# A change to a kernel

A Trainium2 kernel in raw Bass. Each change is traced through the code before it is run; then its result is given, and at the end why.

## The inputs

From the reference program:

~~~python
D_MODEL = 1024
BATCH = 1
SEQ = 256
DEPTH = 2
DEC_BATCH = 8
DEC_SEQ = 8
PAST_LEN = 2048
PAGE_SIZE = 128
MIX_WIDTH = D_MODEL
A_WIDTH = MIX_WIDTH // 2
B_WIDTH = MIX_WIDTH - A_WIDTH
CHUNK_A = 128
A_HEADS = 4
A_HEAD_DIM = A_WIDTH // A_HEADS
B_EXPAND = 128
B_HEADS = B_WIDTH // B_EXPAND
B_DK = B_EXPAND
B_DV = B_WIDTH // B_HEADS
B_QK = B_HEADS * B_DK
CHUNK_B = 64
IN_COLS = 2 * A_WIDTH + 2 * B_QK + 2 * B_WIDTH
SPLITS = [A_WIDTH, 2 * A_WIDTH, 2 * A_WIDTH + B_QK, 2 * A_WIDTH + 2 * B_QK, 2 * A_WIDTH + 2 * B_QK + B_WIDTH]
D_FF = 2816
N_EXPERTS = 8
TOP_K = 2
N_DENSE = (DEPTH + 1) // 2
N_MOE = DEPTH // 2
ALPHA = (2.0 * DEPTH) ** 0.25
BETA = (8.0 * DEPTH) ** -0.25
LN_EPS = 1e-5
RMS_EPS = 1e-6
kernel_name = "hymba_gmlp_hgrn2_deepnorm_adaln_moe_step"
_drawn_inputs = setup_inputs
def setup_inputs(seed: int = 0) -> dict:
    key = jax.random.key(seed)
    ks = jax.random.split(key, 32)
    def nrm(k, shape, scale):
        return jax.random.normal(k, shape, jnp.float32) * scale
    d = D_MODEL
    gate_offset = jnp.concatenate([jnp.zeros((2 * d,), jnp.float32), jnp.ones((d,), jnp.float32),
                                   jnp.zeros((2 * d,), jnp.float32), jnp.ones((d,), jnp.float32)])
    return {
        'x_prompt': nrm(ks[0], (BATCH, SEQ, d), 1.0),
        'x_sample': nrm(ks[1], (DEC_BATCH, DEC_SEQ, d), 1.0),
        'state_hgrn': nrm(ks[2], (DEPTH, DEC_BATCH, B_HEADS, B_DK, B_DV), 0.5),
        'c_prompt': nrm(ks[3], (BATCH, d), 1.0),
        'c_sample': nrm(ks[4], (DEC_BATCH, d), 1.0),
        'w_ada': nrm(ks[5], (DEPTH, d, 6 * d), 0.2 * d ** -0.5),
        'b_ada': nrm(ks[6], (DEPTH, 6 * d), 0.02) + gate_offset,
        'w_in': nrm(ks[7], (DEPTH, d, IN_COLS), d ** -0.5),
        'w_out': nrm(ks[8], (DEPTH, MIX_WIDTH, d), BETA * MIX_WIDTH ** -0.5),
        'a_ln_w': 1.0 + nrm(ks[9], (DEPTH, A_WIDTH), 0.02),
        'a_ln_b': nrm(ks[10], (DEPTH, A_WIDTH), 0.02),
        'a_ws': nrm(ks[11], (DEPTH, A_HEADS, CHUNK_A, CHUNK_A), CHUNK_A ** -0.5),
        'a_bs': 1.0 + nrm(ks[12], (DEPTH, A_HEADS, CHUNK_A), 0.02),
        'lb_logits': nrm(ks[13], (DEPTH, B_QK), 0.5),
        'b_norm_w': 1.0 + nrm(ks[14], (DEPTH, B_DV), 0.02),
        'ln1_w': 1.0 + nrm(ks[15], (DEPTH, d), 0.02),
        'ln1_b': nrm(ks[16], (DEPTH, d), 0.02),
        'ln2_w': 1.0 + nrm(ks[17], (DEPTH, d), 0.02),
        'ln2_b': nrm(ks[18], (DEPTH, d), 0.02),
        'w_ff_gate': nrm(ks[19], (N_DENSE, d, D_FF), d ** -0.5),
        'w_ff_up': nrm(ks[20], (N_DENSE, d, D_FF), d ** -0.5),
        'w_ff_down': nrm(ks[21], (N_DENSE, D_FF, d), BETA * D_FF ** -0.5),
        'w_router': nrm(ks[22], (N_MOE, d, N_EXPERTS), d ** -0.5),
        'e_gate': nrm(ks[23], (N_MOE, N_EXPERTS, d, D_FF), d ** -0.5),
        'e_up': nrm(ks[24], (N_MOE, N_EXPERTS, d, D_FF), d ** -0.5),
        'e_down': nrm(ks[25], (N_MOE, N_EXPERTS, D_FF, d), BETA * D_FF ** -0.5),
    }
def setup_inputs(seed=0):
    import zlib
    import numpy as np
    out = dict(_drawn_inputs(seed))
    spreads = {}
    factors = {'a_ln_w': 8.018, 'a_ln_b': 8.204, 'a_bs': 4.836, 'b_norm_w': 6.038}
    for name, (base, spread) in spreads.items():
        noise = np.random.default_rng([zlib.crc32(name.encode()), seed]).standard_normal(out[name].shape)
        drawn = base * np.exp(spread * noise) if base else spread * noise
        out[name] = __import__('jax').numpy.asarray(drawn.astype(out[name].dtype))
    for name, factor in factors.items():
        out[name] = (out[name] * factor).astype(out[name].dtype)
    return out
~~~

## The kernel

This version passes the check below. Parts that the changes do not touch are left out, as marked.

~~~python
from contextlib import ExitStack
import concourse.bass as bass
from concourse import mybir
ALU = mybir.AluOpType
ACT = mybir.ActivationFunctionType
AX = mybir.AxisListType
F32 = mybir.dt.float32
F32R = mybir.dt.float32r
I32 = mybir.dt.int32
P = 128
class Signal:
    def __init__(self, sem, per=1, base=0):
        self.sem, self.per, self.base = sem, per, base
    def at(self, turn, i=0):
        return turn * self.per + (self.base + i + 1)
def hybrid_trunk(nc, x_prompt, x_sample, state_hgrn, c_prompt, c_sample, w_ada, b_ada, w_in, w_out,
# ... lines 17 to 19 left out
    D = x_prompt.shape[2]
    TP = x_prompt.shape[1]
    NB, DS = x_sample.shape[0], x_sample.shape[1]
    TS = NB * DS
    T = TP + TS
    DEPTH = w_ada.shape[0]
    KD = D // P
    H = a_ws.shape[1]
    AW = H * P
# ... lines 29 to 32 left out
    NM = 6 * KD
    NC = 1 + NB
    TILES = [(0, P), (P, P), (TP, TS)]
    NT = len(TILES)
    VTILES = [(0, 0, P), (1, P, P), (2, TP, TS)]
    H2 = [(half, t) for half in range(2) for t in range(NT)]
    OUT_BANK = (0, 1, 2, 4, 6, 5)
    POOL_OUT = (0, 1)
    CW = 256
    SLOT = KD * CW
# ... lines 43 to 47 left out
    WIN_ORDER = [6, 7, 4, 5, 8, 9, 2, 3, 0, 1, 10, 11]
    ADA_A = 2 * KD * P // CW
    NADA = 6 * D // CW
    NWIN = len(WIN_ORDER)
    NWO = D // CW
    RAW, SPL = 4, 3
# ... lines 54 to 75 left out
    split_keys = [("win", 0, c) for c in WIN_ORDER] + [("wout", 0, c) for c in range(NWO)]
    split_keys += [(k, 0, c) for k, c in FFN_ORDER]
    split_keys += [("win", 1, c) for c in WIN_ORDER] + [("wout", 1, c) for c in range(NWO)]
    split_index = {key: i for i, key in enumerate(split_keys)}
# ... lines 80 to 94 stand in the diff
        n += cnt_
    assert n == NEARLY
    MOD_AT = 1 + min(w for (w, m), g in group_ada.items() if NADA - 1 in g)
    order = [("ada", i) for i in range(8)] + [("w", 0), ("w", 1), ("ada", 8)]
    order += [("w", 2), ("ada", 9), ("w", 3), ("ada", 10), ("ada", 11)]
    a = ADA_A + 4
    for w in range(NWIN - 2):
        n = sum(c for (v, _), c in GROUPS.items() if v == w + 2)
# ... lines 103 to 126 stand in the diff
        landed[key] = (s, 16 * times[s])
    RAW_USES = times[:RAW]
    MOE_RAW0 = ring
    assert NR % SPL == 0 and NR % RAW == 0 and all(w % CW == 0 for _, w in EB)
    with ExitStack() as ctx:
        def sb(name, shape, dt=F32, c=ctx):
            return c.enter_context(nc.sbuf_tensor(name, shape, dt))
        def signal(name, per=1, base=0):
            return Signal(ctx.enter_context(nc.semaphore(name)), per, base)
# ... lines 136 to 149 left out
        NV = NM + 4 * KD + H + 1
        vecT = sb("vecT", [P, DEPTH, NV])
        lbv = sb("lbv", [P, DEPTH, 2, H])
        lnA = sb("lnA", [P, DEPTH, 4 * KD])
        fold = sb("fold", [P, KD, NC])
        warm = sb("warm", [P, 1])
        modT = sb("modT", [P, NM, NC])
# ... lines 157 to 160 left out
        V_ADA, V_LN1W, V_LN1B, V_LN2W, V_LN2B = 0, NM, NM + KD, NM + 2 * KD, NM + 3 * KD
        V_LB, V_BN = NM + 4 * KD, NM + 4 * KD + H
        mixer = ExitStack()
        act_hi = sb("act_hi", [P, KD, T], F32R, c=mixer)
        act_lo = sb("act_lo", [P, KD, T], F32R, c=mixer)
# ... lines 166 to 181 stand in the diff
            with ExitStack() as cx:
                stack_r = sb("stack", [P, KD, 2 * TS], F32R, c=cx)
            lnwb = sb("lnwb", [P, 2, AW], c=c1)
# ... lines 185 to 191 left out
            vmv = sb("vmv", [P, NT, 4], c=c1)
            hmix = ze[:].rearrange("p a h t -> p (a h) t")
            D_, Z = ze[:, 0], ze[:, 1]
# ... lines 195 to 201 stand in the diff
            tok_hi = sb("tok_hi", [P, NT, D], F32R, c=c2)
            tok_lo = sb("tok_lo", [P, NT - 1, D], F32R, c=c2)
            with ExitStack() as cx:
                squares4 = sb("squares4", [P, (NT * NE * P - 4 * T)], c=cx)
                lnx = sb("lnx", [P, 4, T], c=cx)
            with ExitStack() as cx:
                ln_rows = sb("ln_rows", [P, 2, D], c=cx)
            G = sb("G", [P, NT, NE, P], F32R, c=c2)
            y_hi = sb("y_hi", [P, D], F32R, c=c2)
            y_lo = sb("y_lo", [P, D], F32R, c=c2)
# ... lines 212 to 217 stand in the diff
            wslot = sb("wslot", [P, NE], c=c2)
            cnt = sb("cnt", [P, 16], c=c2)
            before = sb("before", [P, P], c=c2)
# ... lines 221 to 231 left out
        with ExitStack() as c3:
            xtok = sb("xtok", [P, NT, D], c=c3)
# ... lines 234 to 243 left out
        banks = ctx.enter_context(nc.psum_tensor("bank", [P, 8, 512], F32))
        bank = [banks[:, i, :] for i in range(8)]
# ... lines 246 to 251 left out
        first_T = signal("first_T")
# ... lines 253 to 259 stand in the diff
        ada_row = signal("ada_row")
        ada_T = signal("ada_T")
        tok_sum = signal("tok_sum", 4)
        mod_read = signal("mod_read", 2)
# ... lines 264 to 269 left out
        h_lo = signal("h_lo", 8)
# ... lines 271 to 300 left out
        cv_out = signal("cv_out")
        ix_ready = signal("ix_ready", H)
        qs_zero = signal("qs_zero")
        ot_mm = signal("ot_mm", 2)
        qs_mm = signal("qs_mm", H)
        osq_ready = signal("osq_ready", NT)
        osum_ready = signal("osum_ready", 2)
        osd_ready = signal("osd_ready", 2)
        on_ready = signal("on_ready", NT)
        oT_mm = signal("oT_mm", NT)
# ... lines 311 to 317 left out
        mix_lo = signal("mix_lo", 1 + NT)
# ... lines 319 to 327 left out
        stat_act = signal("stat_act", 2 * 5)
# ... lines 329 to 377 left out
        f_sd = signal("f_sd")
# ... lines 379 to 385 stand in the diff
        QUARTER_SUMS, MEAN_SUMS, ROOT_ROWS = range(3)
        SUMS_COPIED, MEAN_SQUARED, ROOTED, MEAN_COPIED, ROOT_COPIED = range(5)
# ... lines 388 to 412 left out
            return tiled((e_gate if kind == "gate" else e_up)[0, e])[:, k0:k0 + nk, c0:c0 + w]
# ... lines 414 to 416 left out
        def moe_raw(i):
            return (MOE_RAW0 + i) % RAW
# ... lines 419 to 425 stand in the diff
                if old and old[0] == "ada":
# ... lines 427 to 433 stand in the diff
            for n in range(4):
                load(*loads[n])
            sp.dma_start(xtok[:, 0:2, :], x_prompt[0].rearrange("(t p) d -> p t d", p=P)).then_inc(x_in.sem, 16)
            sp.dma_start(xtok[0:TS, 2, :], x_sample.rearrange("b s d -> (b s) d")).then_inc(x_in.sem, 16)
            for l in range(DEPTH):
                for src, r0 in ((b_ada, V_ADA), (ln1_w, V_LN1W), (ln1_b, V_LN1B), (ln2_w, V_LN2W),
                                (ln2_b, V_LN2B), (lb_logits, V_LB), (b_norm_w, V_BN)):
                    n = src.shape[1] // P
                    sp.dma_start(vrow[r0:r0 + n, l, :], src[l].rearrange("(r p) -> r p", p=P)).then_inc(rows_in.sem, 16)
            sp.dma_start(w_rt[:], tiled(w_router[0])).then_inc(rows_in.sem, 16)
            for n in range(4, len(loads)):
                load(*loads[n])
            def expert_load(i, before_it):
# ... lines 447 to 453 stand in the diff
            def experts(rd):
                for i in range(RAW, NR + RAW):
                    expert_load(i % NR, rd * NR + (NSPLIT + i - RAW + 1))
            for i in range(RAW):
                expert_load(i, None)
            sp.wait_ge(rounds_ready.sem, 1)
# ... lines 460 to 462 left out
            for n, (half, t) in enumerate((half, t) for half in range(2) for t in range(NT)):
                t0, nt = TILES[t]
# ... lines 465 to 471 stand in the diff
        @block.gpsimd
        def _(pool):
            count = [0]
            def link(ins):
                count[0] += 1
                ins.then_inc(pool_link.sem, 1)
                pool.wait_ge(pool_link.sem, count[0])
# ... lines 479 to 514 left out
            for l in range(DEPTH):
                if l == 0:
# ... lines 517 to 522 stand in the diff
                if l:
                    state_in(0)
                    state_in(1)
                pool.memset(S[:], 0.0).then_inc(consts.sem, 1)
# ... lines 527 to 533 left out
                if l == 0:
                    pool.wait_ge(ada_used.sem, NEARLY)
# ... lines 536 to 542 left out
                pool.dma_start(chunkv_prompt[l, 0], vtok[:, 1, :]).then_inc(cv_out.sem, 16)
                pool.dma_start(chunkv_sample[l].rearrange("b s a -> (b s) a"), vtok[0:TS, 2, :]).then_inc(cv_out.sem, 16)
# ... lines 545 to 549 left out
            pool.wait_ge(sp_out.sem, 16 * DEPTH)
            pool.wait_ge(cv_out.sem, 32 * DEPTH)
            for h in range(H):
                pool.wait_ge(st_out[h].sem, 16 * DEPTH)
            pool.affine_select(out=before[:], in_=ones[:], compare_op=ALU.is_ge, fill=0.0, base=-1,
                               pattern=[[1, P]], channel_multiplier=-1).then_inc(consts.sem, 1)
            pool.wait_ge(hs_ready.sem, hs_ready.at(DEPTH - 1, 7))
            pool.wait_ge(hp_ready.sem, hp_ready.at(DEPTH - 1, 7))
# ... lines 558 to 565 left out
            pool.dma_start(ln_rows[:, 0, :], ln2_w[DEPTH - 1].partition_broadcast(P)).then_inc(fin_in.sem, 16)
            pool.dma_start(ln_rows[:, 1, :], ln2_b[DEPTH - 1].partition_broadcast(P)).then_inc(fin_in.sem, 16)
            pool.wait_ge(fin_in.sem, 16 * 2)
            for i, n in enumerate(POOL_OUT):
                half, t = H2[n]
# ... lines 571 to 577 stand in the diff
            return raw_slot(s)
        def chunk_end(key):
            kind, l, c = key
# ... lines 581 to 588 left out
            if kind == "up":
                return u_mm.sem, u_mm.at(c, 1)
            return d_mm.sem, d_mm.at(c, KD - 1)
# ... lines 592 to 602 stand in the diff
            return (0, 7, 3, 4)[f] if p == 0 else 0
        def score_rows(i, t):
            n = VTILES[t][2]
            if t == 2 and i == DIAG:
                return bank[7][0:n, 256:256 + H * n].rearrange("p (h t) -> p h t", h=H)
# ... lines 608 to 618 left out
        def _(pe):
# ... lines 620 to 628 left out
            def ada(i, turn=True):
                w = slot_as(loaded(pe, ("ada", i)), "ada")
                p, half = divmod(i, 2)
                before_it = [j for j in range(p) if ada_bank(j) == ada_bank(p)]
                if half == 0 and before_it:
                    pe.wait_ge(ada_row.sem, before_it[-1] + 1)
                if half == 0 and p == FREE_7 + 1 - FREE_7 % 2:
                    pe.wait_ge(ws_read.sem, ws_read.at(0, 1))
                    pe.wait_ge(P_read.sem, P_read.at(0, DIAG))
                b = bank[ada_bank(p)]
                for kk in range(KD // 2):
                    for g in range(4):
                        last = pe.matmul(b[32 * g:32 * g + 32, 0:P], cT[:, KD // 2 * half + kk, :], w[:, kk, g * P:(g + 1) * P],
                                         start=(half == 0 and kk == 0), stop=(half == 1 and kk == KD // 2 - 1))
                last.then_inc(ada_used.sem, 1)
                if turn and half == 1 and p - adas[0] == 1:
                    ada_turn()
            def ada_turn():
                p = adas[0]
# ... lines 648 to 654 stand in the diff
            def ada_group(l, w, m):
                for i in group_ada.get((w, m), []) if l == 0 else []:
                    ada(i)
# ... lines 658 to 665 left out
            def win_first(l):
                def step(w, m, kk):
                    cols = slice(m * P, (m + 1) * P)
# ... lines 669 to 681 left out
                for ws_ in ((0,), (1,)) if l == 0 else ((0, 1),):
                    for kk in range(KD):
                        if kk % 2 == 0 and ws_[0] == 0:
                            pe.wait_ge(h_lo.sem, h_lo.at(l, kk // 2))
                        for w in ws_:
# ... lines 687 to 694 stand in the diff
                    _, wl = split_chunk(("win", l, WIN_ORDER[1]))
# ... lines 696 to 701 left out
            def win(l, w):
                wh, wl = split_chunk(("win", l, WIN_ORDER[w]))
                tok = WIN_ORDER[w] // 2 in (1, 4)
                for m in range(NT if tok else 2):
# ... lines 706 to 709 left out
                    for kk in range(KD):
# ... lines 711 to 720 left out
                        else:
                            cols = slice(m * P, (m + 1) * P)
                            last = split_mm(b[:, 0:T], act_hi[:, kk, :], act_lo[:, kk, :],
                                            wh[:, kk, cols], wl[:, kk, cols], kk == 0, kk == KD - 1)
# ... lines 725 to 731 stand in the diff
                pe.wait_ge(proj_read.sem, proj_read.at(l, 7))
# ... lines 733 to 745 left out
            def shift(l, i):
# ... lines 747 to 762 left out
            def statistics(l, i):
                a, b = sum_banks(i)
                pe.wait_ge(stat_act.sem, stat_act.at(l, 5 * i + SUMS_COPIED))
# ... lines 766 to 771 left out
            def spread_root(l, i):
                pe.wait_ge(stat_act.sem, stat_act.at(l, 5 * i + MEAN_COPIED))
# ... lines 774 to 779 left out
            def keep_busy(b, n):
                one = ones[:].bitcast(F32R)
                for _ in range(n):
                    pe.matmul(b[:, 0:P], one, one, start=True, stop=True)
            def norm_end(l, i):
                n0 = LATE_AT[2 * l + i]
                for j in range(2):
                    ada(n0 + j, turn=False)
                for m in range(4 if i else KD - 2, KD, 2):
                    pair_sums(l, i, m)
# ... lines 790 to 801 stand in the diff
                ada_turn()
# ... lines 803 to 815 stand in the diff
                    pe.wait_ge(x_in.sem, 16 * 2)
# ... lines 817 to 840 left out
            for l in range(DEPTH):
# ... lines 842 to 976 left out
                if l == 0:
                    first = [(split_chunk((kind, 0, 0)), b0 + m, done) for kind, b0, done in (("gate", 1, g_mm), ("up", 3, u_mm))
                             for m in range(2)]
                    for kk in range(KD):
                        if kk % 2 == 0:
                            pe.wait_ge(h_lo.sem, h_lo.at(0, 4 + kk // 2))
                        for n, ((wh, wl), b, done) in enumerate(first):
                            cols = slice(n % 2 * P, (n % 2 + 1) * P)
# ... lines 985 to 1034 left out
            for a in range(4):
                pe.wait_ge(hp_ready.sem, hp_ready.at(DEPTH - 1, 4 + a))
                pe.wait_ge(hs_ready.sem, hs_ready.at(DEPTH - 1, 4 + a))
                for kk in (2 * a, 2 * a + 1):
# ... lines 1039 to 1047 stand in the diff
                    last = pe.matmul(bank[5][r0:r1, 384 + t * NE:384 + (t + 1) * NE], lgT[:, t0:t0 + r1 - r0], ident[0:NE, 0:NE],
                                     start=True, stop=True)
            last.then_inc(rt_T.sem, 1)
            def places():
                pe.wait_ge(sel_ready.sem, 1)
                pe.wait_ge(consts.sem, 3 + DEPTH)
# ... lines 1054 to 1062 left out
                last.then_inc(pos_mm.sem, 1)
# ... lines 1064 to 1069 stand in the diff
                if p == 0:
# ... lines 1071 to 1110 left out
            def turn(rd, e, b):
# ... lines 1112 to 1237 left out
        def _(act):
            links = [0]
            def link(ins):
                links[0] += 1
                ins.then_inc(act_link.sem, 1)
                act.wait_ge(act_link.sem, links[0])
# ... lines 1244 to 1252 left out
            def ada_rows(i):
                p, half = divmod(i, 2)
                if half == 0:
                    return
                act.wait_ge(ada_used.sem, i + 1)
                if p:
                    act.wait_ge(ada_T.sem, p)
                act.activation(ada_wide, bank[ada_bank(p)][:, 0:P], ACT.Copy).then_inc(ada_row.sem, 1)
# ... lines 1261 to 1274 left out
            def deviation(l, i):
# ... lines 1276 to 1278 left out
                act.activation(lnx[:, 0, :], a[:, 0:T], ACT.Copy).then_inc(stat_act.sem, 1)
                act.wait_ge(stat_mm.sem, stat_mm.at(l, 3 * i + QUARTER_SUMS))
                act.activation(lnx[:, 2, 0:TQ], a[:, 0:TQ], ACT.Square, scale=LN_SUM).then_inc(stat_act.sem, 1)
                act.wait_ge(stat_dve.sem, stat_dve.at(l, 2 * i + VARIANCE))
                act.activation(nmean[:, 0:TQ], nmean[:, 0:TQ], ACT.Sqrt, scale=32.0 * 32.0, bias=eps[:, 2:3]).then_inc(stat_act.sem, 1)
# ... lines 1284 to 1290 stand in the diff
                half, t = H2[i]
                act.wait_ge(h2_T.sem, i + 1)
                act.activation(tok_hi[:, t, 512 * half:512 * half + 512], bank[1 + i % 4][:, :], ACT.Copy).then_inc(h2_hi.sem, 1)
            def modulated(l, i, out):
                sh, sc = 3 * KD * i, 3 * KD * i + KD
                for a in range(4):
                    if (l, i) == (0, 0):
                        act.wait_ge(mod_read.sem, mod_read.at(0, 0))
                    else:
                        act.wait_ge(xn_ready.sem, xn_ready.at(l if i else l - 1, 4 * (1 - i) + a))
                    if i and a == 0:
                        act.wait_ge(sp_out.sem, 16 * (l + 1))
                        act.wait_ge(cv_out.sem, 32 * (l + 1))
                        for s_ in st_out:
                            act.wait_ge(s_.sem, 16 * (l + 1))
                    for kk in (2 * a, 2 * a + 1):
                        last = act.activation(out[:, kk, 0:TP], xT[:, kk, 0:TP], ACT.Identity, scale=modT[:, sc + kk, 0:1],
                                              bias=modT[:, sh + kk, 0:1])
# ... lines 1309 to 1311 left out
                    if (l, i) != (DEPTH - 1, 1):
                        ks = slice(2 * a, 2 * a + 2)
# ... lines 1314 to 1319 stand in the diff
                    act.wait_ge(raw_in[s].sem, rd * (16 * NR // RAW) + 16 * (RAW_USES[s] + i // RAW + 1))
# ... lines 1321 to 1333 left out
            for l in range(DEPTH):
# ... lines 1335 to 1342 stand in the diff
                        make_hi(min(base + w + 2, base + NWIN - 1))
                    what, half = WIN_ORDER[w] // 2, WIN_ORDER[w] % 2
                    for i in [j for kk in range(KD) for j in group_ada.get((0, kk), [])] if (l, w) == (0, 0) else []:
                        ada_rows(i)
                    if w == 8:
                        act.wait_ge(tok_sum.sem, tok_sum.at(l, 3))
                        act.activation(vtok[0:TS, 2, :], vtok[0:TS, 2, :], ACT.Gelu).then_inc(v_sd.sem, 1)
# ... lines 1350 to 1418 left out
                def mixed(t):
                    _, t0, n = VTILES[t]
                    act.wait_ge(ob_ready.sem, ob_ready.at(l, t))
                    act.activation(act_hi[:, H:2 * H, t0:t0 + n], ug[:, H:2 * H, t0:t0 + n], ACT.Copy).then_inc(mix_hi.sem, 1)
                def keep_state(h):
                    act.wait_ge(qs_mm.sem, qs_mm.at(l, h))
# ... lines 1425 to 1447 left out
                deviation(l, 0)
# ... lines 1449 to 1455 stand in the diff
                        for m in range(2):
# ... lines 1457 to 1471 left out
                    deviation(l, 1)
# ... lines 1473 to 1481 stand in the diff
            tokens_high(3)
            act.wait_ge(*chunk_end(split_keys[NSPLIT + 1 - SPL]))
# ... lines 1484 to 1502 left out
            def turned(rd, e, b):
# ... lines 1504 to 1582 left out
        def _(dve):
            links = [0]
            def link(ins):
                links[0] += 1
                ins.then_inc(dve_link.sem, 1)
                dve.wait_ge(dve_link.sem, links[0])
# ... lines 1589 to 1617 left out
            def deviation(l, i):
# ... lines 1619 to 1624 left out
                dve.wait_ge(stat_act.sem, stat_act.at(l, 5 * i + ROOTED))
                dve.reciprocal(nmean[:, 0:TQ], nmean[:, 0:TQ]).then_inc(stat_dve.sem, 1)
                dve.wait_ge(stat_act.sem, stat_act.at(l, 5 * i + MEAN_COPIED))
                for a in range(2):
                    minus_mean(l, i, a)
                dve.wait_ge(stat_act.sem, stat_act.at(l, 5 * i + ROOT_COPIED))
# ... lines 1631 to 1636 left out
            def modulate(l, i, out):
                sh, sc = 3 * KD * i, 3 * KD * i + KD
                def low(a):
                    ks = slice(2 * a, 2 * a + 2)
                    dve.wait_ge(h_hi.sem, h_hi.at(l, 5 * i + a))
                    dve.tensor_tensor(act_lo[:, ks, :], out[:, ks, :], act_hi[:, ks, :].bitcast(F32),
                                      ALU.subtract).then_inc(h_lo.sem, 1)
# ... lines 1644 to 1647 left out
                for a in range(4):
# ... lines 1649 to 1654 stand in the diff
                    if (l, i) == (0, 0) and a == 0:
# ... lines 1656 to 1673 left out
                                             lnA[:, src, w0 + KD + kk:w0 + KD + kk + 1], ALU.mult, ALU.add)
# ... lines 1675 to 1687 stand in the diff
                    src, w0 = (l, V_LN1W) if part else (l - 1, V_LN2W)
# ... lines 1689 to 1698 stand in the diff
                dve.tensor_tensor(tmp.rearrange("p (b s) -> p b s", s=DS), b[:, TP:T].rearrange("p (b s) -> p b s", s=DS),
                                  modT[:, gt + m, 1:NC].unsqueeze(2).to_broadcast([P, NB, DS]), ALU.mult).then_inc(*read)
# ... lines 1701 to 1703 left out
            dve.tensor_copy(cT[:, :, 0:NC], bank[3][:, 0:KD * NC].rearrange("p (k c) -> p k c", c=NC)).then_inc(first_read.sem, 1)
# ... lines 1705 to 1726 left out
            for l in range(DEPTH):
# ... lines 1728 to 1911 left out
                for m in range(KD):
# ... lines 1913 to 1922 left out
                    if m == 0:
                        renew(0, bank[3:5])
# ... lines 1925 to 1932 stand in the diff
                if l == 0:
                    at = {key: split_index[(key[0], 0, key[1])] for key in FFN_ORDER}
# ... lines 1935 to 1972 left out
                    make_lo(at[("gate", 1)])
# ... lines 1974 to 1979 stand in the diff
                        make_lo(at[("down", c)])
                        if c < NFC - 2:
                            make_lo(at[("gate", c + 2)])
# ... lines 1983 to 1993 left out
            def tokens_low(i):
                half, t = H2[i]
                cols = slice(512 * half, 512 * half + 512)
                r0 = TS if t == 2 else 0
                dve.wait_ge(h2_hi.sem, i + 1)
# ... lines 1999 to 2005 stand in the diff
            over_e = lambda r: red[:, r, :].unsqueeze(2).to_broadcast([P, NT, NE])
# ... lines 2007 to 2038 left out
# ... lines 2039 to 2044 stand in the diff
# ... lines 2045 to 2060 left out
            def gated(rd, e, b):
                n, w = NEB * e + b, EB[b][1]
                dve.wait_ge(w_used.sem, w_used.at(rd, MOE_AT[e, "up", b, parts[b] - 1]))
# ... lines 2064 to 2067 left out
            def turned(rd, e, b):
# ... lines 2069 to 2072 left out
            def weighted(rd, e):
                for half in range(2):
                    cols = slice(512 * half, 512 * half + 512)
# ... lines 2076 to 2200 left out
            for i, (half, t) in enumerate(H2):
                n = VTILES[t][2]
                cols = slice(512 * half, 512 * half + 512)
# ... lines 2204 to 2209 left out
            for i, (half, t) in enumerate(H2):
                if i in POOL_OUT:
                    continue
                n = VTILES[t][2]
# ... lines 2214 to 2220 stand in the diff
# ... lines 2221 to 2239 left out
~~~

## The check

Each version is built for the chip and then run in the instruction-level simulator with its race detector on. The run must end, and the outputs must be finite and agree with the reference within bounds. A version can fail by a data race, a semaphore race, a deadlock, NaN or inf, wrong values, a read of memory that it has not written, or a refusal by the build. The simulator fills memory that was never written with NaN and refuses most reads of bytes that still belong to an earlier tile. The race detector takes semaphore waits and drains, with what follows from them, as order. Queue order serves between TensorE's matmuls and transposes, except in the row-tile case below; on another engine it does not order a compute instruction's write after an earlier compute instruction's read, whatever the distance. It also counts as data races, when nothing orders them, two engines on one PSUM bank and 32-partition quadrant, reads included; two matmuls from different row tiles of one tiling mode into one bank and quadrant; and two Pool instructions in which different Q7 cores both read or both write the same 16 partitions, the cores being counted from each operand's start partition. A wait on an engine's compute instruction covers its earlier compute instructions. Most reads of SBUF or PSUM bytes last written under another tensor's name are refused, padding included.

## Change 1, to the kernel above

~~~diff
--- before.py
+++ after.py
@@ -80,15 +80,16 @@
     NSPLIT = len(split_keys)
     NALL = DEPTH * NADA
     GROUPS = {(0, 3): 2, (1, 0): 2}
-    for w in range(2, NWIN - 1):
-        if w == 6:
-            tok = WIN_ORDER[w] // 2 in (1, 4)
-            GROUPS.update({(w, 0): 2, (w, NT - 1 if tok else 1): 2})
-        else:
-            GROUPS.update({(w, 1): 2})
-    LATE = (6, 6, RAW)
+    GROUPS.update({(w, 1): 2 for w in range(2, 8)})
+    LATE = (8, 8, RAW, 4)
     NEARLY = NALL - sum(LATE)
-    LATE_AT = [NEARLY, NEARLY + LATE[0], NEARLY + LATE[0] + LATE[1]]
+    LATE_AT = [NEARLY + sum(LATE[:n]) for n in range(len(LATE))]
+    assert NEARLY == NADA and LATE_AT[2] == NADA + 16
+    def ada_chunk(i):
+        l, c = divmod(i, NADA)
+        if l == 0:
+            return l, c
+        return l, c + {3: 4, 4: 3}.get(c // 4, c // 4) * 4 - c // 4 * 4
     group_ada, n = {}, ADA_A
     for key, cnt_ in GROUPS.items():
         group_ada[key] = list(range(n, n + cnt_))
@@ -103,24 +104,35 @@
         order += [("ada", i) for i in range(a, a + n // 2)] + ([("w", w + 4)] if w + 4 < NWIN else [])
         order += [("ada", i) for i in range(a + n // 2, a + n)]
         a += n
-    late = {split_index["gate", 0, 1]: 0, split_index["win", 1, WIN_ORDER[2]]: 1}
+    EXTRA = RAW + 2
+    SPARE = {LATE_AT[n] + j: EXTRA + j for n in (0, 3) for j in range(4)}
+    SPARE.update({LATE_AT[1] + 2: EXTRA + 1, **{LATE_AT[1] + 3 + j: EXTRA + 4 + j for j in range(3)}})
+    before_w = {split_index["gate", 0, 0]: [LATE_AT[0] + j for j in (0, 1, 2)],
+                split_index["gate", 0, 1]: [LATE_AT[0] + j for j in (3, 4, 5, 6, 7)],
+                split_index["up", 0, 3]: [LATE_AT[1] + j for j in (2, 3, 4, 5)],
+                split_index["win", 1, WIN_ORDER[2]]: [LATE_AT[1] + j for j in (0, 1, 6, 7)]}
     for i in range(NWIN, NSPLIT):
-        order += [("ada", LATE_AT[late[i]] + j) for j in range(LATE[late[i]])] if i in late else []
-        order += [("w", i)]
-    order += [("ada", i) for i in range(LATE_AT[2], NALL)]
+        order += [("ada", j) for j in before_w.get(i, [])] + [("w", i)]
+    order += [("ada", LATE_AT[3] + j) for j in (0, 1, 2)] + [("ada", LATE_AT[2] + j) for j in range(RAW)]
+    order += [("ada", LATE_AT[3] + 3)]
     assert sorted(i for k, i in order if k == "ada") == list(range(NALL))
     assert sorted(i for k, i in order if k == "w") == list(range(NSPLIT))
-    turned = [("w", split_index["win", 1, c]) for c in WIN_ORDER[:2]] + [("ada", LATE_AT[1] + j) for j in range(LATE[1])]
+    turned = [("w", split_index["win", 1, c]) for c in WIN_ORDER[:2]] + [("ada", LATE_AT[1] + j) for j in (0, 1, 6, 7)]
     turned += [("w", split_index["win", 1, c]) for c in WIN_ORDER[2:4]]
-    TURNED = dict(zip(turned, (0, 1, 2, 3, 2, 3, 0, 2, 3, 0)))
-    loads, landed, times, holds, ring = [], {}, [0] * (RAW + 2), [None] * (RAW + 2), 0
+    TURNED = dict(zip(turned, (0, 1, 2, 3, 2, 3, 0, 1)))
+    NSLOTS = EXTRA + 7
+    loads, landed, times, holds, ring = [], {}, [0] * NSLOTS, [None] * NSLOTS, 0
     for key in order:
         if key[1] < (NWIN if key[0] == "w" else NEARLY):
             s = key[1] % 2 if key[0] == "w" else 2 + key[1] % 4
+        elif key[0] == "ada" and key[1] in SPARE:
+            s = SPARE[key[1]]
         else:
             if key == turned[0]:
                 turn0 = ring
             s, ring = (turn0 + TURNED[key] if key in TURNED else ring) % RAW, ring + 1
+            if key == turned[-1]:
+                ring += 2
         loads.append((key, s, holds[s]))
         times[s] += 1
         holds[s] = key
@@ -166,16 +178,17 @@
         lvl_mask = sb("lvl_mask", [P, NL - 1, P], c=mixer)
         keep = sb("keep", [P, T], c=mixer)
         with ExitStack() as c1:
-            vtok = sb("vtok", [P, NT, AW], c=c1)
-            itok = sb("itok", [P, NT, AW], c=c1)
+            vitok = sb("vitok", [P, 2 * NT * AW], c=c1)
+            vtok, itok = (vitok[:, i * NT * AW:(i + 1) * NT * AW].rearrange("p (t n) -> p t n", n=AW) for i in range(2))
             ug = sb("ug", [P, 2 * H, T], c=c1)
-            q = sb("q", [P, H, T], c=c1)
-            k = sb("k", [P, H, T], c=c1)
+            qk = sb("qk", [P, 2 * H * T], c=c1)
+            q, k = (qk[:, i * H * T:(i + 1) * H * T].rearrange("p (h t) -> p h t", t=T) for i in range(2))
             fe = sb("fe", [P, H, T], c=c1)
             bc = sb("bc", [P, H, T], c=c1)
             ze = sb("ze", [P, 2, H, T], c=c1)
-            S = sb("S", [P, H, T], c=c1)
-            kdsp = sb("kdsp", [P, SLOT], c=c1)
+            skdsp = sb("skdsp", [P, H * T + SLOT], c=c1)
+            S = skdsp[:, 0:H * T].rearrange("p (h t) -> p h t", t=T)
+            kdsp = skdsp[:, H * T:H * T + SLOT]
             kd = kdsp[:, 0:NT * AW].rearrange("p (t n) -> p t n", n=AW)
             stp = kdsp[:, NT * AW:SLOT].rearrange("p (h v) -> p h v", v=P)
             st = sb("st", [P, 2, NB, P], c=c1)
@@ -195,7 +208,8 @@
             states = [st[:, 0], st[:, 1]] + [a.rearrange("p h t -> p (h t)")[:, 0:NB * P].rearrange("p (b v) -> p b v", v=P)
                                              for a in (Z, D_)]
             qs = bc[:].rearrange("p h t -> p (h t)")
-            osq = k[:].rearrange("p h t -> p (h t)")[:, 0:2 * AW].rearrange("p (i n) -> p i n", n=AW)
+            osq = qk[:, H * T:H * T + 2 * AW].rearrange("p (i n) -> p i n", n=AW)
+            spare = [skdsp[:, 0:SLOT], qk[:, 0:SLOT], ug[:].rearrange("p h t -> p (h t)")[:, 0:SLOT], vitok[:, 0:SLOT]]
             ms, rs = vmv, vstat
         with ExitStack() as c2:
             accT = sb("accT", [P, KD, T], c=c2)
@@ -212,6 +226,9 @@
             sil2 = sb("sil", [P, 2, 512], c=c2)
             aa2 = sb("aa", [P, 2, 512], c=c2)
             sil, aa = (a[:].rearrange("p c n -> p (c n)")[:, 0:2 * T] for a in (sil2, aa2))
+            with ExitStack() as cx:
+                ff_spare = sb("ff_spare", [P, 3, SLOT], c=cx)
+            spare += [ff_spare[:, i, :] for i in range(3)]
             lg = sb("lg", [P, 8, NT, NE], c=c2)
             cmp = sb("cmp", [P, 2, NT, NE, NE], c=c2)
             red = sb("red", [P, 8, NT], c=c2)
@@ -253,7 +270,7 @@
         first_read = signal("first_read")
         vec_ready = signal("vec_ready")
         lt_exp = signal("lt_exp")
-        raw_in = [signal(f"raw_in{i}") for i in range(RAW + 2)]
+        raw_in = [signal(f"raw_in{i}") for i in range(NSLOTS)]
         hi_ready = signal("hi_ready")
         lo_ready = signal("lo_ready")
         ada_used = signal("ada_used")
@@ -379,7 +396,8 @@
         f_scaled = signal("f_scaled")
         f_rs = signal("f_rs")
         f_by_rs = signal("f_by_rs")
-        out_done = [signal(f"out_done{i}") for i in range(2 * NT)]
+        rows_done = signal("rows_done")
+        pool_rows_done = signal("pool_rows_done")
         outs = signal("outs")
         TQ = T // 4
         LN_SUM = 1.0 / (32.0 * D)
@@ -419,7 +437,19 @@
         def raw_slot(s):
             if s < RAW:
                 return raw[:, s, :]
-            return st[:].rearrange("p a b v -> p (a b v)") if s == RAW else kdsp[:]
+            if s >= EXTRA:
+                return spare[s - EXTRA]
+            return st[:].rearrange("p a b v -> p (a b v)") if s == RAW else kdsp
+        def spare_free(s, l):
+            if s == EXTRA:
+                return [(qs_mm.sem, qs_mm.at(l, H - 1))]
+            if s == EXTRA + 1:
+                return [(osum_ready.sem, osum_ready.at(l, 1))]
+            if s == EXTRA + 2:
+                return [(mix_lo.sem, mix_lo.at(l, NT))]
+            if s == EXTRA + 3:
+                return [(ix_ready.sem, ix_ready.at(l, H - 1)), (oT_mm.sem, oT_mm.at(l, NT - 1)), (cv_out.sem, 32 * (l + 1))]
+            return [(h_lo.sem, h_lo.at(0, 7))]
         @block.sync
         def _(sp):
             def load(key, s, old):
@@ -427,7 +457,10 @@
                     sp.wait_ge(ada_used.sem, old[1] + 1)
                 elif old:
                     sp.wait_ge(lo_ready.sem, old[1] + 1)
-                what = ("ada",) + divmod(key[1], NADA) if key[0] == "ada" else split_keys[key[1]]
+                if s >= EXTRA:
+                    for free in spare_free(s, int(key[1] >= LATE_AT[3])):
+                        sp.wait_ge(*free)
+                what = ("ada",) + ada_chunk(key[1]) if key[0] == "ada" else split_keys[key[1]]
                 sp.dma_start(slot_as(raw_slot(s), what[0]), chunk_source(*what)).then_inc(raw_in[s].sem, 16)
             sp.dma_start(crow[0:1, :], c_prompt).then_inc(crow_in.sem, 16)
             sp.dma_start(crow[1:NC, :], c_sample).then_inc(crow_in.sem, 16)
@@ -447,7 +480,7 @@
                 e, kind, b, part = MOE_ORDER[i]
                 s = moe_raw(i)
                 if before_it is None:
-                    sp.wait_ge(ada_used.sem, NALL - RAW + i + 1)
+                    sp.wait_ge(ada_used.sem, LATE_AT[2] + i + 1)
                 else:
                     sp.wait_ge(lo_ready.sem, before_it)
                 sp.dma_start(expert_slot(raw, s, kind, b), expert_source(e, kind, b, part)).then_inc(raw_in[s].sem, 16)
@@ -465,7 +498,10 @@
                 cols = slice(D // 2 * half, D // 2 * (half + 1))
                 if n < RAW:
                     sp.wait_ge(raw_in[n].sem, rounds * (16 * NR // RAW) + 16 * (RAW_USES[n] + 1))
-                sp.wait_ge(out_done[n].sem, 1)
+                if n in POOL_OUT:
+                    sp.wait_ge(pool_rows_done.sem, POOL_OUT.index(n) + 1)
+                else:
+                    sp.wait_ge(rows_done.sem, n - len(POOL_OUT) + 1)
                 dst = y_prompt[0, t0:t0 + nt, cols] if t < 2 else y_sample.rearrange("b s d -> (b s) d")[:, cols]
                 sp.dma_start(dst, xtok[0:nt, t, cols]).then_inc(outs.sem, 16)
             sp.wait_ge(outs.sem, 16 * 2 * NT)
@@ -517,6 +553,7 @@
                     pool.wait_ge(hs_ready.sem, 1)
                 else:
                     pool.wait_ge(x_ready.sem, x_ready.at(l - 1, 1))
+                    pool.wait_ge(ada_used.sem, LATE_AT[2])
                 pool.dma_start(ws[:], a_ws[l].rearrange("h t s -> t h s")).then_inc(prep_in.sem, 16)
                 def state_in(h):
                     pool.dma_start(states[h], state_hgrn[l, :, h].rearrange("b d v -> d b v")).then_inc(st_in[h].sem, 16)
@@ -571,7 +608,7 @@
                 nt = VTILES[t][2]
                 cols = slice(512 * half, 512 * half + 512)
                 pool.wait_ge(f_by_rs.sem, i + 1)
-                pool.tensor_tensor(xtok[0:nt, t, cols], xtok[0:nt, t, cols], ln_rows[0:nt, 1, cols], ALU.add).then_inc(out_done[n].sem, 1)
+                pool.tensor_tensor(xtok[0:nt, t, cols], xtok[0:nt, t, cols], ln_rows[0:nt, 1, cols], ALU.add).then_inc(pool_rows_done.sem, 1)
         def loaded(eng, key):
             s, value = landed[key]
             eng.wait_ge(raw_in[s].sem, value)
@@ -592,11 +629,11 @@
         FREE_7 = group_ada[5, 1][0] // 2
         def ada_bank(p):
             if p >= NEARLY // 2:
-                return (5, 4, 6, 4, 6, 7, 5, 4)[p - NEARLY // 2]
+                return (5, 4, 5, 6, 4, 6, 7, 5, 5, 4, 7, 6)[p - NEARLY // 2]
             return (6, 5 if ADA_A // 2 <= p < FREE_7 else 7)[p % 2]
         ada_wide = wide[:, 2 * CW - P:2 * CW]
         one_of_four = ident[:].rearrange("p (m c) -> p m c", m=4)[:, :, 0:NC]
-        MOD_BEFORE = {ADA_A // 2: (0, 0), NADA // 2: (0, 1), NEARLY // 2: (1, 0), LATE_AT[2] // 2: (1, 1)}
+        MOD_BEFORE = {ADA_A // 2: (0, 0), NADA // 2: (0, 1), LATE_AT[1] // 2: (1, 0), LATE_AT[2] // 2: (1, 1), LATE_AT[3] // 2: (2, 0)}
         def scatter_bank(e, m):
             return (5, 7, 3, 4, 6)[m % 5] if e == NE - 1 else 0
         def gather_bank(p, f):
@@ -648,7 +685,7 @@
                 pe.wait_ge(ada_row.sem, p + 1)
                 if p in MOD_BEFORE:
                     pe.wait_ge(mod_read.sem, mod_read.at(*MOD_BEFORE[p]))
-                c = p % (NADA // 2)
+                c = ada_chunk(2 * p)[1] // 2
                 pe.matmul(bank[0][:, 4 * NC * c:4 * NC * (c + 1)], ada_wide, one_of_four,
                           start=True, stop=True).then_inc(ada_T.sem, 1)
                 adas[0] += 1
@@ -687,8 +724,6 @@
                             for m in range(2):
                                 step(w, m, kk)
                         if l and kk in (1, 3):
-                            ada(LATE_AT[1] + (4 if kk == 1 else 5), turn=False)
-                        if l and kk in (3, 7):
                             ada_turn()
                     ada_group(l, ws_[0], 3 - 3 * ws_[0])
                 if l:
@@ -725,7 +760,7 @@
                     last.then_inc(proj.sem, 1)
                     n_proj[0] += 1
                     ada_group(l, w, m)
-                    if (l, w, m) == (0, NWIN - 1, 0):
+                    if (l, w, m) == (0, MOD_AT, 0):
                         ada_turn()
             def diagonal(l):
                 pe.wait_ge(fg_ready.sem, fg_ready.at(l))
@@ -790,12 +825,14 @@
                 if i:
                     statistics(l, i)
                     ada_turn()
-                    keep_busy(bank[5], 8)
+                    ada(n0 + 2, turn=False)
                     spread_root(l, i)
-                    keep_busy(bank[5], 8)
-                    ada(n0 + 2, turn=False)
-                    keep_busy(bank[5], 16)
-                    ada(n0 + 3, turn=False)
+                    for j in range(3, 6):
+                        ada(n0 + j, turn=False)
+                    pe.wait_ge(stat_act.sem, stat_act.at(l, 5 * i + ROOT_COPIED))
+                    ada_turn()
+                    for j in range(6, 8):
+                        ada(n0 + j, turn=False)
                     return
                 ada(n0 + 2, turn=False)
                 statistics(l, i)
@@ -803,13 +840,17 @@
                 ada(n0 + 3, turn=False)
                 spread_root(l, i)
                 if l == 0:
-                    keep_busy(bank[7], 12)
+                    for j in range(4, 6):
+                        ada(n0 + j, turn=False)
+                    pe.wait_ge(stat_act.sem, stat_act.at(l, 5 * i + ROOT_COPIED))
+                    ada_turn()
+                    for j in range(6, 8):
+                        ada(n0 + j, turn=False)
+                    ada_turn()
+                    return
+                ada(LATE_AT[3], turn=False)
                 pe.wait_ge(stat_act.sem, stat_act.at(l, 5 * i + ROOT_COPIED))
-                if LATE[2 * l + i] > 4:
-                    ada(n0 + 4, turn=False)
                 ada_turn()
-                if LATE[2 * l + i] > 5:
-                    ada(n0 + 5, turn=False)
             def turn_x(n):
                 t, t0, nt = VTILES[n // 2]
                 if n == 0:
@@ -1039,9 +1080,12 @@
                     last = pe.matmul(bank[5][0:NE, 0:T], w_rt[:, kk, :], hf[:, kk, :], start=(kk == 0), stop=(kk == KD - 1))
                 if a == 3:
                     last.then_inc(rt_mm.sem, 1)
+                else:
+                    ada(LATE_AT[3] + 1 + a, turn=False)
                 if a == 2:
                     turn_tokens(0)
             turn_tokens(1)
+            ada_turn()
             pe.wait_ge(rt_row.sem, 1)
             for t in range(NT):
                 for r0, r1, t0 in rows_of[t]:
@@ -1064,6 +1108,7 @@
             turn_tokens(2)
             turn_tokens(3)
             turn_tokens(4)
+            ada_turn()
             places()
             turn_tokens(5)
             def fill(rd, p, f):
@@ -1284,7 +1329,7 @@
                 act.wait_ge(stat_mm.sem, stat_mm.at(l, 3 * i + MEAN_SUMS))
                 act.activation(lnx[:, 3, :], bank[3][:, 0:T], ACT.Copy, scale=LN_SUM).then_inc(stat_act.sem, 1)
                 if not i:
-                    ada_rows(LATE_AT[2 * l + i] + 3)
+                    ada_rows(LATE_AT[2 * l] + 3)
                 act.wait_ge(stat_mm.sem, stat_mm.at(l, 3 * i + ROOT_ROWS))
                 act.activation(nmean.rearrange("p (j t) -> p j t", j=4), banks[:, 0:4, 512 - TQ:512], ACT.Copy).then_inc(stat_act.sem, 1)
             def tokens_high(i):
@@ -1314,6 +1359,10 @@
                         act.wait_ge(hp_ready.sem, hp_ready.at(l, 4 * i + a))
                         act.wait_ge(hs_ready.sem, hs_ready.at(l, 4 * i + a))
                         act.activation(act_hi[:, ks, :], out[:, ks, :], ACT.Copy).then_inc(h_hi.sem, 1)
+                    if l == 0 and i and a < 2:
+                        ada_rows(LATE_AT[0] + 5 + 2 * a)
+                    if l and i == 0 and a < 3:
+                        ada_rows(LATE_AT[1] + 3 + 2 * a)
             def expert_hi(rd, first, upto):
                 for i in range(first, upto + 1):
                     s = moe_raw(i)
@@ -1335,8 +1384,6 @@
                 modulated(l, 0, hmix)
                 base = split_index[("win", l, WIN_ORDER[0])]
                 if l:
-                    ada_rows(LATE_AT[1] + 3)
-                    ada_rows(LATE_AT[1] + 5)
                     make_hi(base + 2)
                 for w in range(NWIN):
                     if w != 1:
@@ -1449,7 +1496,6 @@
                 modulated(l, 1, hf)
                 if l == 0:
                     make_hi(split_index["gate", 0, 1])
-                    ada_rows(LATE_AT[0] + 5)
                     at = {key: split_index[(key[0], 0, key[1])] for key in FFN_ORDER}
                     make_hi(at[("gate", 1)])
                     for c in range(NFC):
@@ -1473,9 +1519,11 @@
             tokens_high(0)
             act.wait_ge(rt_mm.sem, 1)
             act.activation(lgT[:], bank[5][0:NE, 0:T], ACT.Copy).then_inc(rt_row.sem, 1)
+            ada_rows(LATE_AT[3] + 1)
             tokens_high(1)
             act.wait_ge(*chunk_end(split_keys[NSPLIT - SPL]))
             expert_hi(0, 0, 0)
+            ada_rows(LATE_AT[3] + 3)
             tokens_high(2)
             act.wait_ge(rt_sub.sem, 1)
             act.activation(lg[:, 1], lg[:, 1], ACT.Exp).then_inc(rt_exp.sem, 1)
@@ -1649,6 +1697,8 @@
                     ks = slice(2 * a, 2 * a + 2)
                     if (l, i) != (0, 0):
                         normalise(l if i else l - 1, 1 - i, a)
+                    if (l, i, a) == (DEPTH - 1, 1, 0):
+                        last_shift()
                     link(dve.tensor_tensor(samples(out[:, ks, TP:T]), samples(xT[:, ks, TP:T]), per_seq(sc + 2 * a, 2), ALU.mult))
                     dve.tensor_tensor(samples(out[:, ks, TP:T]), samples(out[:, ks, TP:T]), per_seq(sh + 2 * a, 2),
                                       ALU.add).then_inc(hs_ready.sem, 1)
@@ -1675,13 +1725,17 @@
                 last.then_inc(x_ready.sem, 1)
                 dve.wait_ge(x_ready.sem, x_ready.at(src, 1 - i))
             def modulation(l, part):
-                a, b = ((0, 2 * KD), (2 * KD, NM if l == 0 else 5 * KD), (5 * KD, NM))[part]
-                dve.wait_ge(ada_T.sem, l * (NADA // 2) + b * P // (2 * CW))
-                bias = vecT[:, l, V_ADA + a:V_ADA + b].unsqueeze(2).to_broadcast([P, b - a, NC])
-                link(dve.tensor_tensor(modT[:, a:b, :], bank[0][:, a * NC:b * NC].rearrange("p (m c) -> p m c", c=NC), bias, ALU.add))
+                a, b = ((0, 2 * KD), (2 * KD, NM) if l == 0 else (2 * KD, 3 * KD), (5 * KD, NM))[part]
+                def with_bias(a, b):
+                    bias = vecT[:, l, V_ADA + a:V_ADA + b].unsqueeze(2).to_broadcast([P, b - a, NC])
+                    return dve.tensor_tensor(modT[:, a:b, :], bank[0][:, a * NC:b * NC].rearrange("p (m c) -> p m c", c=NC), bias, ALU.add)
+                dve.wait_ge(ada_T.sem, (ADA_A // 2, NADA // 2)[part] if l == 0 else (LATE_AT[1] // 2, LATE_AT[2] // 2, NALL // 2)[part])
+                link(with_bias(a, b))
                 if part == 2:
                     return
                 sc = 4 * KD if part else KD
+                if l and part:
+                    link(with_bias(sc, sc + KD))
                 ins = dve.tensor_scalar(modT[:, sc:sc + KD, :], modT[:, sc:sc + KD, :], 1.0, None, ALU.add)
                 if (l, part) != (0, 0):
                     link(ins)
@@ -1689,10 +1743,20 @@
                     w, b = (vecT[:, src, w0 + KD * j:w0 + KD * (j + 1)].unsqueeze(2).to_broadcast([P, KD, NC]) for j in range(2))
                     scale, shift = modT[:, sc:sc + KD, :], modT[:, sc - KD:sc, :]
                     link(dve.tensor_tensor(fold[:], scale, b, ALU.mult))
-                    link(dve.tensor_tensor(shift, shift, fold[:], ALU.add))
+                    if l and part:
+                        shift_in = vecT[:, l, V_ADA + sc - KD:V_ADA + sc].unsqueeze(2).to_broadcast([P, KD, NC])
+                    else:
+                        shift_in = shift
+                    link(dve.tensor_tensor(shift, shift_in, fold[:], ALU.add))
                     ins = dve.tensor_tensor(scale, scale, w, ALU.mult)
                 ins.then_inc(mod_read.sem, 1)
                 dve.wait_ge(mod_read.sem, mod_read.at(l, part))
+            def last_shift():
+                a, b = 3 * KD, 4 * KD
+                dve.wait_ge(ada_T.sem, LATE_AT[3] // 2)
+                dve.tensor_tensor(modT[:, a:b, :], modT[:, a:b, :], bank[0][:, a * NC:b * NC].rearrange("p (m c) -> p m c", c=NC),
+                                  ALU.add).then_inc(mod_read.sem, 1)
+                dve.wait_ge(mod_read.sem, mod_read.at(2, 0))
             def add_gated(m, b, gt, ready, read):
                 dve.scalar_tensor_tensor(xT[:, m, 0:TP], b[:, 0:TP], modT[:, gt + m, 0:1], xT[:, m, 0:TP], ALU.mult, ALU.add)
                 tmp = nmean[:, m % 2 * TS:(m % 2 + 1) * TS]
@@ -1925,8 +1989,6 @@
                         expand(2)
                     if m == 1:
                         center(l, 0, 0)
-                    if m == 1 and l == 0:
-                        modulation(1, 0)
                 center(l, 0, KD - 1)
                 deviation(l, 0)
                 modulate(l, 1, hf)
@@ -1974,6 +2036,8 @@
                     for c in range(NFC - 1):
                         if c:
                             gather_down(c - 1)
+                        if c == 1:
+                            modulation(1, 0)
                         product(c)
                         make_lo(at[("up", c + 1)])
                         low_part(c)
@@ -1999,7 +2063,6 @@
                 dve.tensor_tensor((tok_hi if t == 2 else tok_lo)[r0:P, t, cols], bank[1 + i % 4][r0:P, :],
                                   tok_hi[r0:P, t, cols].bitcast(F32), ALU.subtract).then_inc(h2_lo.sem, 1)
             tokens_low(0)
-            modulation(DEPTH - 1, 2)
             tokens_low(1)
             dve.wait_ge(rt_T.sem, 1)
             link(dve.tensor_copy(lg[:, 0], bank[5][:, 384:384 + NT * NE].rearrange("p (t e) -> p t e", e=NE)))
@@ -2039,6 +2102,7 @@
             tokens_low(3)
             tokens_low(4)
             tokens_low(5)
+            modulation(DEPTH - 1, 2)
             link(dve.tensor_tensor(lg[:, 1], lg[:, 1], over_e(2), ALU.mult))
             link(dve.tensor_tensor(lg[:, 4], lg[:, 1], sel, ALU.mult))
             link(dve.tensor_reduce(red[:, 3, :], lg[:, 4], AX.X, ALU.add))
@@ -2214,7 +2278,7 @@
                 cols = slice(512 * half, 512 * half + 512)
                 dve.wait_ge(f_scaled.sem, i + 1)
                 dve.scalar_tensor_tensor(xtok[0:n, t, cols], xtok[0:n, t, cols], fmv[0:n, t, 3:4], ln_rows[0:n, 1, cols],
-                                         ALU.mult, ALU.add).then_inc(out_done[i].sem, 1)
+                                         ALU.mult, ALU.add).then_inc(rows_done.sem, 1)
 _INS = ['x_prompt', 'x_sample', 'state_hgrn', 'c_prompt', 'c_sample', 'w_ada', 'b_ada', 'w_in', 'w_out', 'a_ln_w', 'a_ln_b',
         'a_ws', 'a_bs', 'lb_logits', 'b_norm_w', 'ln1_w', 'ln1_b', 'ln2_w', 'ln2_b', 'w_ff_gate', 'w_ff_up', 'w_ff_down',
         'w_router', 'e_gate', 'e_up', 'e_down']
~~~

### Trace

1. The hunks in order.
- GROUPS and LATE: late chunks become (8, 8, 4, 4); `ada_chunk` permutes layer 1 chunks.
- Load order: new SPARE slots 6 to 12, `before_w`, TURNED, `ring += 2`.
- Buffers: `vitok`, `qk`, `skdsp` merged; `spare`, `ff_spare` added.
- Semaphores: `raw_in` grows to 13; six `out_done` become `rows_done` and `pool_rows_done`.
- `raw_slot`, `spare_free`, the loader's waits, expert waits, Pool's wait before `a_ws`.
- `ada_bank`, `MOD_BEFORE`, the column in `ada_turn`.
- PE placement of ada chunks in `win_first`, `win`, `norm_end`, router and end.
- ACT `ada_rows` places; DVE `modulation` and `last_shift`.

2. Counts. KD=8, NM=48, CW=256, NADA=24, NALL=48, ADA_A=8. LATE sums to 24, so NEARLY=24 and LATE_AT=[24,32,40,44]. GROUPS holds (0,3), (1,0), and six for w=2..7: 8 groups of 2, 16 chunks, 8..23. The assert after the loop wants n == NEARLY: 8+16=24, which agrees. MOD_AT = 1+7 = 8. The order loop runs a from 12: w+2 from 2 to 11 adds 12 chunks, reaching 24.

3. `ada_chunk`: for l=1, c//4 of 3 becomes 4, and 4 becomes 3. Indices 24..35 give chunks 0..11 (columns to 3*KD); 36..39 give 16..19 (m 32..39, the scale); 40..43 give 12..15 (m 24..31, shift); 44..47 give 20..23 (m 40..47). But LATE_AT[2]=40 and the ring holds 40..43, while SPARE for n=3 holds 44..47. `last_shift` waits ada_T 22, which is 44 chunks and includes shift 12..15. `modulation(1,0)` waits 16 turns, so chunks 0..7, m 0..15. Part 1 waits 20 turns and uses m 16..23 and sc=32..39. Part 2 waits 24 and uses 40..47. Consistent.

4. Slot assignment. SPARE: 24..27 to slots 6..9; 44..47 to 6..9; 34 to 7; 35,36,37 to 10,11,12. Ring: 28..31, 32,33,38,39, 40..43. `before_w` covers 24..31, 34..37, 32,33,38,39; order appends 44,45,46, 40..43, 47. All covered once. TURNED keys: w, w, 32, 33, 38, 39, w, w with offsets 0,1,2,3,2,3,0,1. `before_w` of WIN_ORDER[2] puts four ada before it, so the ring order is w0,w1,32,33,38,39,w2,w3. Slot turn0+2 is held by 32 and reused by 38 after `ada_used` 33, fine. Ring advances by 8, plus 2. After w3 in slot turn0+1, the next is turn0+10 mod 4 = turn0+2, held by 38, legal.

5. Does the expert ring still match? `expert_load(i, None)` waits `ada_used` 40+i+1 for slot `moe_raw(i)`=(ring+i)%4. The last four ring entries are 40..43 in slots ring..ring+3, matching. The wait for slot times uses `RAW_USES`, from times[:4], consistent.

6. `ada_used` is a count, so PE must process chunks in index order. Norm 0,0: 24..31: n0+0,1,2,3, then 4,5, 6,7. Norm (0,1): n0=32: 0,1,2,3,4,5,6,7 to 39. Norm (1,0): 40..43 then `ada(44)`. Router: a=0,1,2 gives 45,46,47. In order, all 48. The loads, however, put 34 to 37 ahead of 32 and 33; those sit in separate slots, so the load of 32 or 33 does not wait for the use of 34 to 37.

7. Turns. `ada_turn` runs adas in order. Early ones: `ada(i)` with turn turns at half 1 when p-adas==1, so the turn lags one pair. After chunk 23 (p=11), adas 11; the extra turn at (0, MOD_AT=8, 0) brings it to 12. Norm (0,0): turn at `ada_turn()` after n0+2? One unseen-adjacent call stands in `statistics... ada(n0+2)...` context: the shown lines after statistics include one left visible as line 802. The diff context shows `statistics(l, i)` and then `ada(n0 + 3)` with one hidden line between hunks, at new line 839. Turns needed: 4 for 24..31. Visible: after ROOT_COPIED, after 7, making two, plus the hidden line 802 and one in `pair_sums` context (790 region).

8. That count can be checked against the old code. Old LATE=6 at norm (0,0): 3 pairs, turns: hidden x, plus one at the end, leaving p=2 of it (chunk 5). The line "ada_turn()" after the ROOT_COPIED wait is the last. Pair p0 and pair p1 need turns; the context line `ada_turn()` numbered 803 of the old file stands in the listing before 803 to 815, between statistics and `ada(n0+3)`... The listing prints `ada_turn()` at line 802, so statistics, turn, ada(n0+3). Old (0,0): turns are p12 and p13, with the third pair's turn elsewhere.9. Correcting step 8: printed turns in the old code after the early 16 are 2, 1, 2, 2, or 7 for 8 pairs. In the new code after 12 they are 3, 2, 2, 2, 2, or 11 for 12. Both leave one in left-out lines, probably in the layer 0 FFN, so the total is consistent. Row copies: ACT does p=14 and p=15 in `modulated(0, 1)`, and p=17, 18, 19 in `modulated(1, 0)`. PE's turn 14 waits row 15, which ACT copies at a=0 after `xn_ready`; DVE needs ROOT_COPIED for that, already past. No cycle shows.

10. Bank 0 columns. Turn p writes 36c to 36c+35; c reaches 11, ending at 431, while the root rows use 432..511. Turn 16 waits mod_read 3, given by `modulation(1, 0)` in the FFN at c == 1, which needs ada_T 16. Turn 20 waits 4, turn 22 waits 5. `mod_read.at(2, 0)` = 2*2+1 = 5, and `last_shift` makes the fifth increment. Order closes for bank 0.

11. Who reads the shift columns m 24..31 of `modT`? `modulation(1, 1)` writes them as bias plus fold, then `last_shift` adds bank 0 in place. The call stands in `modulate`, at (1, 1, 0), after `normalise(1, 0, 0)` and before the sample multiply. DVE's own reads come later, behind `dve.wait_ge(mod_read.sem, mod_read.at(2, 0))`.

12. ACT also reads them: `act.activation(out[:, kk, 0:TP], xT[:, kk, 0:TP], ACT.Identity, scale=modT[:, sc + kk, 0:1], bias=modT[:, sh + kk, 0:1])`, with sh=24 for i=1. Which wait covers the new write? For (1, 1) the branch taken is `xn_ready.at(l, 4 * (1 - i) + a)`, here a=0. The other waits are `sp_out`, `cv_out`, `st_out`, all DMA counts for outputs. The `mod_read` wait belongs to (0, 0) alone.

13. Can xn_ready come after `last_shift`? The loop calls `normalise(..., a)` first, and that helper yields the normalised `xT` pair ACT waits for. Its body is left out, but the printed neighbours after it carry `hs_ready`, not `xn_ready`. So the increment belongs to an instruction issued ahead of `last_shift`. ACT can read columns 24 and 25 while DVE is still waiting for ada_T 22 or writing them. The a=1 wait follows `last_shift` and is safe; a=0 is not. ACT's other waits imply nothing about DVE's write.

14. Remaining places. `rows_done` is raised by DVE in i order with POOL_OUT 0,1 skipped: n=2 waits 1, n=5 waits 4. Slot 9 (`vitok`, n=3) waits `ix_ready`, `oT_mm` and `cv_out`; slot 6 waits `qs_mm`; Pool's new `ada_used` 40 covers layer 0's chunks, all below 40, before layer 1 writes. Slots 10..12 wait `h_lo` 8 of layer 0. The `ff_spare` address and the total are not formable from the printed allocations.

15. Forecast: the arithmetic and the slots hold, but ACT's bias read of `modT[:, 24:26, 0]` for the last modulation is not ordered against the in-place add of `last_shift`. The race detector should report this first. If it were not reported, ACT would be likely to use the incomplete shift and give wrong values.

Verdict before the run: it fails with a data race (chance of passing: 14 in 100).

### Result

The version failed with a data race.

~~~text
RaceCondition: Single-core race (core 0)
READ(modT) without proper synchronization with prior op WRITE(modT) which is DVE instruction #657, but this READ is only synchronized with DVE instructions through #656.
Prior Instruction I-16680 : DVE TensorTensor wait:S[ada_T]>=22 out=[dt.float32@modT_set+216:[[432, 128], [1, 72]]] in=[dt.float32@modT_set+216:[[432, 128], [1, 72]], dt.float32@bank_set+216:[[4096, 128], [1, 72]]] op=AluOpType.add  update:S[mod_read]++1
Current Instruction I-13024 : ACT Activation wait:S[st_out3]>=32 out=[dt.float32@hf_set:[[2560, 128], [1, 256]]] in=[dt.float32@xT_set:[[2560, 128], [1, 256]], dt.float32@modT_set+216:[[432, 128], [1, 1]], dt.float32@modT_set+288:[[432, 128], [1, 1]], 0] func=ActivationFunctionType.Identity 
~~~

## Trying a fix

Step 13 found it. The message's WRITE, DVE instruction #657 (I-16680, wait `ada_T`>=22), is the add in `last_shift`; the READ, I-13024, takes its bias at `modT` offset 216 = 24*NC. ACT must wait for `mod_read.at(2, 0)`, the fifth increment, once; later pairs inherit it.

~~~diff
--- before.py
+++ after.py
@@ -1344,4 +1344,6 @@
                     else:
                         act.wait_ge(xn_ready.sem, xn_ready.at(l if i else l - 1, 4 * (1 - i) + a))
+                    if (l, i, a) == (DEPTH - 1, 1, 0):
+                        act.wait_ge(mod_read.sem, mod_read.at(2, 0))
                     if i and a == 0:
                         act.wait_ge(sp_out.sem, 16 * (l + 1))
~~~

The write raises `mod_read` to 5 and ACT now waits for that before its first bias read. `last_shift` needs turns up to 21, whose last row ACT copies in `deviation(1, 0)`, before this wait, so no cycle shows. No printed increment follows the fifth. The main risk is a second fault that this race hid, such as the spare slots' spaces or the PSUM banks of the last pairs, which rest on left-out lines. Chance of passing: 72 in 100.

The patched version failed with a data race.

~~~text
PsumBankConflict: PSUM bank conflict (core 0): PE WRITE(bank) and the earlier DVE READ(bank) both use PSUM bank 0, partitions 0-31, and nothing orders them: the earlier instruction is DVE instruction #704 and engine PE is only synchronized with DVE instructions through #700. Two engines may not access one 2048-byte PSUM bank within the same 32-partition quadrant at the same time, reads included and whether or not their bytes overlap (here partitions 0-127 on DVE and 0-127 on PE): the bank is one single-ported RAM per partition and the hardware does not arbitrate. On trn2 the NEFF runs to completion and NRT reports TRAINIUM_NC_ERROR_TYPE_PSUM_COLLISION (NRT_EXEC_COMPLETED_WITH_ERR, code 1004), a colliding read can return corrupted data and a colliding Activation or DVE write is mostly dropped; measured for every pairing of a PE write, an Activation read or write and a DVE read or write in one block, clean across quadrants and across banks. Order the two with a semaphore wait, or put them on different banks. (neuron-cc's scheduler fences such pairs, in a pass concourse does not run; Ti
~~~

### A second try, on top of the first

The first race is gone and another, which it hid, now shows; the first cause stands. DVE #704 reads `bank` 0; the only printed match is `with_bias` in `modulation(DEPTH - 1, 2)`, moved behind `tokens_low(5)`. The three one-instruction calls ahead of it are likely #701 to #703, so PE knows DVE only up to #700. Part 2 adds nothing to `mod_read`; the PE write is likely in `places` or a first fill. The message's tail is cut. The read must precede an instruction PE already waits for. Behind `tokens_low(1)` it comes before the selection, which likely raises `sel_ready`, and `places()` waits for that. A PE wait before `places()` could deadlock if left-out DVE lines wait for `pos_mm`; one behind it may be too late.

~~~diff
--- before.py
+++ after.py
@@ -2067,4 +2067,5 @@
             tokens_low(0)
             tokens_low(1)
+            modulation(DEPTH - 1, 2)
             dve.wait_ge(rt_T.sem, 1)
             link(dve.tensor_copy(lg[:, 0], bank[5][:, 384:384 + NT * NE].rearrange("p (t e) -> p t e", e=NE)))
@@ -2105,5 +2106,4 @@
             tokens_low(4)
             tokens_low(5)
-            modulation(DEPTH - 1, 2)
             link(dve.tensor_tensor(lg[:, 1], lg[:, 1], over_e(2), ALU.mult))
             link(dve.tensor_tensor(lg[:, 4], lg[:, 1], sel, ALU.mult))
~~~

The bank 0 read now comes before #700, which PE already covers. DVE waits there for `ada_T` 24. PE makes that turn after `turn_tokens(4)`, which likely needs only `tokens_low(0)`, and after row 24, which ACT copies before `tokens_high(2)`; neither printed path needs DVE beyond `tokens_low(1)`, so no cycle shows. The remaining risk is a third hidden fault, likely in later uses of banks 6 and 7 or in the `ff_spare` bytes. Chance of passing: 80 in 100.

The patched version passed the check.

The run confirms both edits together; the patched version was not run on a chip. The patch cures both races. It gives up the change's late place for `modulation(DEPTH - 1, 2)`: DVE now waits for `ada_T` 24 before the selection. "The read must precede an instruction PE already waits for" is too strong: a new `mod_read` increment and a PE wait before the conflicting write would do. That this write is in `places` or a first fill was guessed, and which wait of PE now covers the moved read rests on left-out lines.

## Why change 1 failed

A wait on a DVE increment covers a DVE write only if it counts that instruction or a later one; `xn_ready` was raised earlier. The rule is from the Trainium skill's architecture page: engines run in parallel and only semaphores order them. In the kernel before the change the whole shift was written by `modulation(1, 1)`, whose call site is left out; likely it preceded the `xn_ready` increments, which then covered it. A chip could read the shift before the bank 0 part is added, so harm is real; it was not run there.

The second fault falls under the PSUM page of the Trainium skill: two engines may not access one bank and quadrant at once, whichever columns they use. Before the change the last `modulation` stood between `tokens_low(0)` and `tokens_low(1)`, ahead of what PE later waits for. The change put it behind `tokens_low(5)` and gave PE no wait for it. The printed part of the message does not place the PE write; a first gather, for which `gather_bank(0, 0)` gives bank 0, is one candidate, and a matmul in `places`, whose bank is left out, is another.

The trace in hindsight. The forecast was right. Steps 12 and 13 decided it, by the right cause; step 13 rested on the left-out body of `normalise`, and the message confirms it with #656 and #657. Step 8 is false: "Old (0,0): turns are p12 and p13"; old `NEARLY` was 48 − 16 = 32, so late pairs began at p = 16, giving 16 and 17. Step 7 places a turn in "`pair_sums` context (790 region)"; the printed lines of `norm_end` before `statistics` hold only `ada` and `pair_sums` calls, and step 9 rightly moves the missing turn to left-out lines. Step 10's "Order closes for bank 0" is false, as the second run shows: it tested the turns but no later PE write to bank 0 against the later `modulation(DEPTH - 1, 2)`. Steps 7 to 9 lean on left-out turns; the failing result does not settle them, but the patched version keeps them and passed.

To carry over. When part of a table's update, or the read of a PSUM bank, is moved into a later instruction, check every access on another engine: a semaphore raised by an earlier instruction of the moved one's engine does not cover it.
